# A change to a kernel

A Trainium2 kernel in Tile for eight cores. Each change is traced through the code before it is run; then its result is given, and at the end why.

## The inputs

From the reference program:

~~~python
D_MODEL = 1024
BATCH = 1
SEQ = 512
DEPTH = 2
HEAD_DIM = 64
A_GROUPS = 4
A_WIDTH = A_GROUPS * HEAD_DIM
A_CHUNK = 128
B_HEADS = 4
B_WIDTH = B_HEADS * HEAD_DIM
RET_CHUNK = 128
ROPE_BASE = 10000.0
C_HEADS = 8
C_KV_HEADS = 2
C_WIDTH = C_HEADS * HEAD_DIM
C_KV_WIDTH = C_KV_HEADS * HEAD_DIM
CMP_BLOCK = 32
CMP_STRIDE = 16
SEL_BLOCK = 64
N_SEL = 8
WINDOW = 512
Q_BLOCK = 128
D_MIX = A_WIDTH + B_WIDTH + C_WIDTH
IN_COLS = 2 * A_WIDTH + 4 * B_WIDTH + C_WIDTH + 6 * C_KV_WIDTH + 3 * C_HEADS
D_FF = 2816
CONV_WIDTH = 3
DN_ALPHA = (2 * DEPTH) ** 0.25
DN_BETA = (8 * DEPTH) ** -0.25
LN_EPS = 1e-5
NEG = -1e30
BIG = 1e30
kernel_name = 'hymba_style_gmlp_retnet_nsa_deepnorm_block'
_first_inputs = setup_float32
_narrow_inputs = setup_float32
~~~

The reference program's inputs, by name, type and shape, before any split over the cores:

~~~text
x: bfloat16 [1, 512, 1024]
c: bfloat16 [1, 1024]
w_ada: bfloat16 [2, 1024, 6144]
b_ada: bfloat16 [2, 6144]
w_in: bfloat16 [2, 1024, 2840]
a_ln_g: bfloat16 [2, 4, 64]
a_ln_b: bfloat16 [2, 4, 64]
a_ws: bfloat16 [2, 4, 128, 128]
a_bs: bfloat16 [2, 4, 128]
b_gn_g: bfloat16 [2, 4, 64]
b_gn_b: bfloat16 [2, 4, 64]
c_pos_k: bfloat16 [2, 32, 64]
c_w1_k: bfloat16 [2, 2048, 64]
c_w2_k: bfloat16 [2, 64, 64]
c_pos_v: bfloat16 [2, 32, 64]
c_w1_v: bfloat16 [2, 2048, 64]
c_w2_v: bfloat16 [2, 64, 64]
w_out: bfloat16 [2, 1024, 1024]
ln1_g: bfloat16 [2, 1024]
ln1_b: bfloat16 [2, 1024]
w_up: bfloat16 [2, 1024, 5632]
conv_w: bfloat16 [2, 3, 5632]
conv_b: bfloat16 [2, 5632]
w_down: bfloat16 [2, 2816, 1024]
ln2_g: bfloat16 [2, 1024]
ln2_b: bfloat16 [2, 1024]
~~~

## The kernel

This version passes the check below. Parts that the changes do not touch are left out, as marked.

~~~python
import numpy as np
import ml_dtypes
from contextlib import ExitStack
from concourse import mybir
import concourse.bass as bass
BF = mybir.dt.bfloat16
F32 = mybir.dt.float32
I32 = mybir.dt.int32
AF = mybir.ActivationFunctionType
OP = mybir.AluOpType
AX = mybir.AxisListType
ET = mybir.EngineType
GROUPS = [list(range(8))]
ALL = ("core_a", "core_b", "hbm")
ALPHA = float(4 ** 0.25)
EPS = 1e-5
NEG = -1e30
LNEXP = "natural_log_exp_and_others"
def input_shard_spec():
    return {"w_ada": (None, ALL, None), "c": (None, ALL)}
def _tables():
    p = np.arange(128)
# ... lines 23 to 59 left out
def kernel(tc, ins, outs):
# ... lines 61 to 66 left out
    NC = cst_np.shape[1]
    sp = nc.sync
    MM = nc.tensor.matmul
    SYNC = mybir.DependencyInfo(mybir.DependencyClass.Sync, mybir.DependencyReason.DATA)
    with ExitStack() as es:
        W = es.enter_context(tc.sbuf_pool(name="wts", bufs=1))
        A = es.enter_context(tc.sbuf_pool(name="act", bufs=1))
        PS = es.enter_context(tc.psum_pool(name="ps", bufs=8))
        es.enter_context(tc.manual_schedule(engines={ET.PE, ET.SP, ET.Pool}))
        def bank(name, shape=(128, 512), dt=F32):
            return PS.tile(list(shape), dt, name=name, tag="b")
        def bc(ap, n):
            return ap.unsqueeze(2).to_broadcast([ap.shape[0], ap.shape[1], n])
        def enter(outs):
            st = ExitStack()
            cc = st.enter_context(tc.collective(replica_groups=GROUPS, shared_outs=outs, sems=len(outs)))
            return cc, st
        def exchange(pairs, entry=None, **word):
            cc, st = entry or enter([p[0] for p in pairs])
            with st:
                incs = [cc.remote_dma_broadcast_einops(p[0], p[1], remote_sem=s, **(p[2] if len(p) > 2 else word)) for s, p in zip(cc.sems, pairs)]
                for s, p, inc in zip(cc.sems, pairs, incs):
                    cc.wait_inc(s, inc, acquire=[p[0]])
        c_t = W.tile([128, 1], BF, name="c_t")
        sp.dma_start(out=c_t[:], in_=ins["c"][0, :].unsqueeze(1))
        wada = [[W.tile([128, 2048], BF, name=f"wada{l}_{i}", tag=f"wada{i}") for i in range(3)] for l in range(2)]
        sp.dma_start(out=wada[0][0][:], in_=ins["w_ada"][0, :, 0:2048])
        vec = [(W.tile([48, 128], BF, name=f"vecb{l}"), W.tile([32, 128], BF, name=f"vecl{l}")) for l in range(2)]
        sp.dma_start(out=vec[0][0][:], in_=ins["b_ada"][0].rearrange("(m p) -> m p", p=128))
        cst = W.tile([128, NC], BF, name="cst")
        sp.dma_start(out=cst[:, 0:272], in_=cst_d[:, 0:272])
        x_t = W.tile([128, 4, 1024], BF, name="x_t", tag="wup", bufs=2)
# ... lines 99 to 101 left out
        pair = sp.snap(pid // 2)
        quad = sp.snap(pid // 4)
        xo_t = W.tile([64, 1024], BF, name="xo_t")
        flag = W.tile([128, 2], F32, name="flag")
        sp.dma_start(out=flag[:], in_=flag_d[bass.ds(pid * 128, 128), :])
        sp.dma_start(out=xo_t[:], in_=ins["x"][0, bass.ds(pid * 64, 64), :])
        def load_vec(l, q):
            loads = [lambda: q.dma_start(out=vec[l][0][:], in_=ins["b_ada"][l].rearrange("(m p) -> m p", p=128))]
            for i, nm in enumerate(("ln1_g", "ln1_b", "ln2_g", "ln2_b")):
                loads.append(lambda i=i, nm=nm: q.dma_start(out=vec[l][1][8 * i:8 * i + 8, :], in_=ins[nm][l].rearrange("(m p) -> m p", p=128)))
            return loads
        condf = W.tile([128, 1], F32, name="condf")
        nc.scalar.activation(condf[:], c_t[:], AF.Silu)
        zt = W.tile([128, 256], BF, name="zt")
# ... lines 116 to 118 left out
        def after(i, j):
            tc.add_manual_dep(i.ins, j.ins.name, SYNC, reason="pace")
        def bulk(out, in_, depth=4, gate=None):
            i = sp.dma_start(out=out, in_=in_)
            if gate is not None:
                after(i, gate)
            if len(chain) >= depth:
                after(i, chain[-depth])
            chain.append(i)
        NIN = 1280
# ... lines 129 to 133 left out
            def kv():
                for h in range(2):
                    bulk(w[:, 4 * h:4 * h + 4, 0:768], src[:, 4 * h:4 * h + 4, 2048:2816])
# ... lines 137 to 145 left out
            def tm_cols(gate=None):
                for i, off in enumerate((0, 256, 1024, 1280)):
                    bulk(w[:, :, 1024 + 64 * i:1088 + 64 * i], src[:, :, bass.ds(pair * 64 + off, 64)], gate=gate if i == 0 else None)
                    for _ in range(2):
                        if extra:
                            extra.pop(0)()
# ... lines 152 to 167 left out
        def load_w1(l, extra=(), gate=None):
            w = w1_t
            bulk(w[0:64, :, 0:64], ins["c_w1_k"][l].rearrange("(i d) e -> d i e", d=64), gate=gate)
            for _ in range(4):
                if extra:
                    extra.pop(0)()
            bulk(w[64:128, :, 64:128], ins["c_w1_v"][l].rearrange("(i d) e -> d i e", d=64))
            w1.append(w)
        def load_small(l):
            pos = W.tile([32, 128], BF, name=f"pos{l}")
            w2 = W.tile([128, 64], BF, name=f"w2_{l}")
            ws = W.tile([128, 128], BF, name=f"ws{l}")
            bs = W.tile([128, 1], BF, name=f"bs{l}")
            gb = W.tile([128, 4, 64], BF, name=f"gb{l}")
# ... lines 182 to 190 left out
        def load_cv(l):
            cv = W.tile([4, 704], BF, name=f"cvr{l}")
            small[l]["cv"] = cv
            loads = []
            for j in range(2):
                loads.append(lambda j=j: sp.dma_start(out=cv[0:3, 352 * j:352 * j + 352], in_=ins["conv_w"][l][:, bass.ds(pid * 352 + 2816 * j, 352)]))
                loads.append(lambda j=j: sp.dma_start(out=cv[3:4, 352 * j:352 * j + 352], in_=ins["conv_b"][l][bass.ds(pid * 352 + 2816 * j, 352)].unsqueeze(0)))
            return loads
        def load_wout(l, gate=None, extra=()):
            extra = list(extra)
            w = W.tile([128, 8, 1024], BF, name=f"wout{l}", tag="wout", bufs=2)
# ... lines 202 to 213 left out
        def load_wup(l, hs=(0, 1), gate=None):
            if 0 in hs:
                wup.append(W.tile([128, 8, 704], BF, name=f"wup{l}", tag="wup", bufs=2))
            w = wup[l]
            src = ins["w_up"][l].rearrange("(k p) c -> p k c", p=128)
            for h in hs:
                for j in range(2):
                    bulk(w[:, 4 * h:4 * h + 4, 352 * j:352 * j + 352], src[:, 4 * h:4 * h + 4, bass.ds(pid * 352 + 2816 * j, 352)], gate=gate)
                    gate = None
        def load_wdown(l, gate=None):
            w = W.tile([128, 3, 1024], BF, name=f"wdn{l}", tag="wdn")
            src = ins["w_down"][l]
            for j in range(3):
                n = 128 if j < 2 else 96
                bulk(w[0:n, j, :], src[bass.ds(pid * 352 + 128 * j, n), :], gate=gate if j == 0 else None)
            wdn.append(w)
        def load_wada(l, i, gate=None, extra=()):
            for h in range(2):
                bulk(wada[l][i][:, 1024 * h:1024 * h + 1024], ins["w_ada"][l, :, 2048 * i + 1024 * h:2048 * i + 1024 * h + 1024], gate=gate if h == 0 else None)
                for _ in range(2):
                    if extra:
                        extra.pop(0)()
        smalls = [load_small(l) for l in range(2)]
# ... lines 237 to 243 left out
        win_t = W.tile([128, 8, NIN], BF, name="win")
        w1_t = W.tile([128, 32, 128], BF, name="w1")
        t2 = W.tile([128, 512], BF, name="t2")
        t3 = W.tile([128, 512], BF, name="t3")
        va = W.tile([128, 4, 2, 65], BF, name="va")
        ones1k = W.tile([128, 128], BF, name="ones1k")
        nc.gpsimd.memset(ones1k[:], 1.0 / 1024)
        cmp_k = W.tile([128, 512], BF, name="cmp_k")
        qsel = W.tile([128, 4, 128], BF, name="qsel")
        kz = [W.tile([128, 128 if b == 0 else 512], BF, name=f"kz{b}") for b in range(3)]
        q = W.tile([128, 512], BF, name="q")
        gt = W.tile([128, 512], BF, name="gt")
        rr = [W.tile([128, 512], BF, name=f"rr{a}") for a in range(2)]
        pc = W.tile([128, 512], BF, name="pTc")
        vca = W.tile([128, 65], BF, name="vca")
        Y3 = W.tile([128, 4, 3, 128], BF, name="Y3")
        nc.gpsimd.memset(gt[:], 0.0)
        nc.gpsimd.memset(t2[0:64], 0.0)
        nc.gpsimd.memset(t3[0:64], 0.0)
        nc.gpsimd.memset(va[:, :, :, 64:65], 1.0)
        nc.gpsimd.memset(rr[0][0:64], 0.0)
        nc.gpsimd.memset(rr[1][0:64], 0.0)
        nc.gpsimd.memset(kz[0][0:64], 0.0)
        for b in range(3):
            nc.vector.tensor_copy(kz[b][64:128], cols[64:128, 4 + b:5 + b].to_broadcast([64, kz[b].shape[1]]))
        nc.vector.tensor_copy(qsel[64:128], bc(cols[64:128, 0:4], 128))
        nc.gpsimd.memset(cmp_k[:], 0.0)
        nc.gpsimd.memset(pc[:], 0.0)
        nc.gpsimd.memset(vca[:], 0.0)
        nc.gpsimd.memset(vca[0:32, 64:65], 1.0)
        rot = W.tile([128, 2048], BF, name="rot")
        cond = W.tile([128, 2], BF, name="cond")
        nc.vector.tensor_copy(cond[:, 0:1], condf[:])
        condlo = nc.vector.tensor_tensor(cond[:, 1:2], condf[:], cond[:, 0:1], op=OP.subtract)
        def warm(n, rhs):
            ps = bank("warm")
            for _ in range(n):
                MM(ps[:, 0:rhs.shape[-1]], zt[:, 0:128], rhs, start=True, stop=True)
# ... lines 282 to 285 left out
        dum = W.tile([128, 1], F32, name="dum")
        def preload(func, src):
            nc.scalar.activation(dum[0:1, :], src, func, scale=0.0)
        def zero(ps, n):
            MM(ps[:, 0:n], zt[:, 0:128], zt[:, 0:n], start=True, stop=False, skip_group_check=True)
        def ada_part(specs, n, name):
            ps = bank(f"ada_{name}")
            for i, (l, m) in enumerate(specs):
                mm = MM(ps[:, 2 * i:2 * i + 2], wada[l][m // 16][:, (m % 16) * 128:(m % 16 + 1) * 128], cond[:], start=True, stop=True)
            part = A.tile([128, n], F32, name=f"adap_{name}")
            mm = nc.vector.tensor_reduce(part[:], ps[:, 0:2 * n].rearrange("p (n t) -> p n t", t=2), AX.X, OP.add)
            def finish(reduce=True, allp=None):
                if allp is None:
                    allp = A.tile([128, 8, n], F32, name=f"adaa_{name}", tag="adaa")
                    exchange([(allp[:], part[:])], repeat="R p f -> S p R f")
                if not reduce:
                    return allp
                res = W.tile([128, n], F32, name=f"adar_{name}")
                nc.vector.tensor_reduce(res[:], allp[:].rearrange("p r f -> p f r"), AX.X, OP.add)
                return res
            finish.part = part
            return finish, mm
        mod = [W.tile([128, 48], F32, name=f"mod{l}") for l in range(2)]
# ... lines 309 to 312 left out
        def load_vecT(l):
            ps = bank(f"vecps{l}", (128, 1024), BF)
            MM(ps[:, 0:48], vec[l][0][:], ident[0:48, 0:48], is_transpose=True)
            v = W.tile([128, 80], F32, name=f"vecT{l}")
            nc.vector.tensor_copy(v[:, 0:48], ps[:, 0:48])
            vecT.append(v)
        def load_vecL(l):
            ps = bank(f"veclps{l}", (128, 1024), BF)
            MM(ps[:, 0:32], vec[l][1][:], ident[0:32, 0:32], is_transpose=True)
            nc.vector.tensor_copy(vecT[l][:, 48:80], ps[:, 0:32])
        hT = [A.tile([128, 2, 8, 64], BF, name=f"hT0{h}", tag=f"hT{h}") for h in range(4)]
# ... lines 324 to 331 left out
        sc1p = W.tile([128, 8], F32, name="sc1p")
# ... lines 333 to 339 left out
        xres = A.tile([128, 8, 64], F32, name="xres0", tag="xres", bufs=2)
        hx = A.tile([128, 8, 64], BF, name="hx", tag="pT10")
        def own0():
            ps = bank("xoT", (128, 1024), BF)
            for k in range(8):
                MM(ps[:, k * 64:(k + 1) * 64], xo_t[:, k * 128:(k + 1) * 128], ident[0:64, 0:64], is_transpose=True)
            v = ps[:, 0:512].rearrange("p (k t) -> p k t", k=8)
            t = A.tile([128, 8, 64], F32, name="hx32", tag="cv0", bufs=2)
            nc.vector.tensor_tensor(t[:], v, bc(sc1p[:], 64), op=OP.mult)
            nc.vector.tensor_tensor(hx[:], t[:], bc(mod[0][:, 0:8], 64), op=OP.add)
            return v
        load_win(0, gate0, smalls[0][1])
        def loads_0(gate):
            load_w1(0, (), gate)
            for f in small[0]["rest"]:
                f()
            extra = load_cv(0)
            for i in (1, 2):
                load_wada(0, i, extra=extra)
            load_wout(0)
            load_wup(0, (0,))
        def loads_1(gate):
            for i in range(3):
                load_wada(1, i, gate if i == 0 else None)
            load_wup(0, (1,))
        def loads_a(gate):
            load_wdown(0, gate)
            load_win(1, None, smalls[1][1])
            for f in load_cv(1):
                f()
        def loads_b(gate):
            load_wout(1, gate)
            load_wup(1)
            load_wdown(1)
        hflag = W.tile([128, 1], F32, name="hflag")
        def prep_pt(l):
            s = small[l]
            ps = bank(f"prept{l}", (128, 1024), BF)
            MM(ps[:, 0:32], s["pos"][:], ident[0:32, 0:32], is_transpose=True)
            posT = W.tile([128, 32], BF, name=f"posT{l}")
            nc.vector.tensor_copy(posT[:], ps[:, 0:32])
            s.update(posT=posT)
        def prep(l):
# ... lines 383 to 387 left out
            gbh = W.tile([128, 2, 64], BF, name=f"gbh{l}")
            nc.vector.tensor_scalar(gbh[:], s["gb"][:, 2:4, :], hflag[:, 0:1], None, op0=OP.mult)
            wsT = W.tile([128, 128], BF, name=f"wsT{l}")
            nc.vector.scalar_tensor_tensor(wsT[:], ps[:, 0:128], flag[:, 0:1], tril, op0=OP.mult, op1=OP.mult)
            bsf = W.tile([128, 1], F32, name=f"bsf{l}")
            nc.vector.tensor_tensor(bsf[:], s["bs"][:], flag[:, 0:1], op=OP.mult)
            s.update(wsT=wsT, bsf=bsf, gbh=gbh)
        def prep_pos(l):
            s = small[l]
            pb = bank(f"posb{l}")
            for i in range(32):
                MM(pb[:, 0:1], w1[l][:, i, :], s["posT"][:, i:i + 1], start=(i == 0), stop=(i == 31))
            posb = W.tile([128, 1], F32, name=f"posb{l}")
            nc.vector.tensor_copy(posb[:], pb[:, 0:1])
            s["posb"] = posb
        def prep_cv(l):
            s = small[l]
            ps = bank(f"prepc{l}", (128, 1024), BF)
            for j in range(6):
                o = 352 * (j // 3) + 128 * (j % 3)
                n = 128 if j % 3 < 2 else 96
                MM(ps[0:n, 4 * j:4 * j + 4], s["cv"][:, o:o + n], ident[0:4, 0:4], is_transpose=True)
            cvT = W.tile([128, 6, 4], F32, name=f"cvT{l}")
            v = ps[:, 0:24].rearrange("p (j f) -> p j f", j=6)
            nc.vector.tensor_copy(cvT[0:96], v[0:96])
            for j in (0, 3):
                nc.vector.tensor_copy(cvT[96:128, j:j + 2, :], v[96:128, j:j + 2, :])
            s["cvT"] = cvT
        def rsqrt_a(dst, src):
            nc.vector.tensor_scalar(dst, src, 0.0, EPS, op0=OP.max, op1=OP.add)
        def rsqrt_b(dst):
            nc.scalar.activation(dst, dst, AF.Ln)
            nc.scalar.activation(dst, dst, AF.Exp, scale=-0.5)
        kvt = {}
        kvx = []
        def pair_kv(l, engines):
            t = W.tile([128, 8, 2, 256], BF, name=f"kvx{l}", tag="wup", bufs=2)
            for i, o in enumerate((0, 128, 384, 640)):
                dst = t[:, :, i // 2].rearrange("p k (g a d) -> p k g a d", g=2, a=2)[:, :, :, i % 2]
                src = win[l][:, :, o:o + 128].rearrange("p k (g d) -> p k g d", g=2)
                e = engines[i % len(engines)]
                if e is nc.scalar:
                    e.activation(dst, src, AF.Copy)
                else:
                    e.tensor_copy(dst, src)
            kvx.append(t)
        def kv_outs():
            if not kvt.get("new"):
                kcvc = A.tile([128, 8, 64], BF, name="kcvc", tag="pT21")
                vsw = A.tile([128, 8, 64], BF, name="vsw", tag="pT11")
                kvt.update(kcvc=kcvc, vsw=vsw, new=True)
            return [kz[1][0:64].rearrange("p (r t) -> p r t", r=8), kz[2][0:64].rearrange("p (r t) -> p r t", r=8), kvt["kcvc"][:], kvt["vsw"][:]]
        def kv_own(l, hk):
            w = win[l]
            V, S = nc.vector, nc.scalar
            pa, pb_ = bank(f"kva{l}"), bank(f"kvb{l}")
            ko = [A.tile([64, 8, 64], BF, name=f"ko{b}", tag=f"pT1{2 + b}") for b in range(2)]
            co = [A.tile([128, 8, 64], BF, name=f"co{b}", tag=f"pT2{2 + b}") for b in range(2)]
            outs_ = kv_outs()
            def lhs(k, kind, g):
                if kind < 2:
                    o = 256 + 256 * kind + 64 * g
                    return w[:, k, o:o + 64]
                return kvx[l][:, k, kind - 2, 128 * g:128 * g + 128]
            zero(pa, 256)
            zero(pb_, 256)
            for kh in range(2):
                for kind in range(4):
                    for g in range(2):
                        o = 128 * (kind % 2) + 64 * g
                        dst = pa[0:64, o:o + 64] if kind < 2 else pb_[:, o:o + 64]
                        for k in range(4 * kh, 4 * kh + 4):
                            MM(dst, lhs(k, kind, g), hk(k), start=False, stop=(k == 7), skip_group_check=True)
            for b in range(2):
                def put(dst, ps):
                    p = dst.shape[0]
                    src = ps[0:p, 128 * b:128 * b + 128].rearrange("p (g t) -> p g t", g=2).unsqueeze(2).to_broadcast([p, 2, 4, 64])
                    return dst[:].rearrange("p (g r) t -> p g r t", g=2), src
                S.activation(*put(ko[b], pa), AF.Copy)
                last = V.tensor_copy(*put(co[b], pb_))
            a2a = dict(rearrange="R p S f -> S p R f")
            return [(o, i[:], a2a) for o, i in zip(outs_, (ko[0], ko[1], co[0], co[1]))], last
        def mixer(l, hT, mid, mid2):
            return mixer_body(l, hT, mid, mid2)
        def mixer_body(l, hT, mid, mid2):
            s = small[l]
            w = win[l]
            V, S = nc.vector, nc.scalar
            def rhs(k):
                return hT[k // 2][:, k % 2].rearrange("p r t -> p (r t)")
            def rotary1():
                ms = []
                for a, src in enumerate((t2, t3)):
                    m1 = A.tile([128, 512], BF, name=f"rm1{a}")
                    nc.gpsimd.tensor_tensor(m1[64:128], src[64:128], rot[64:128, 1024 * a:1024 * a + 512], op=OP.mult)
                    ms.append(m1)
                return ms
            def rotary2(ms):
                for a, src in enumerate((t2, t3)):
                    ps = bank(f"rot{l}_{a}")
                    MM(ps[:], perm, src[:], start=True, stop=True)
                    m2 = A.tile([128, 512], BF, name=f"rm2{a}")
                    V.tensor_tensor(m2[64:128], ps[64:128, :], rot[64:128, 1024 * a + 512:1024 * a + 1024], op=OP.mult)
                    nc.gpsimd.tensor_tensor(rr[a][64:128], ms[a][64:128], m2[64:128], op=OP.add)
# ... lines 492 to 517 left out
            zA = A.tile([128, 4, 128], F32, name="zA")
            vB = A.tile([128, 4, 64], BF, name="vB")
            thg = A.tile([128, 4, 64], F32, name="thg", tag="thg")
            sg = A.tile([128, 4, 64], BF, name="sg")
            stA = A.tile([128, 4, 6], F32, name="stA")
            mv = A.tile([128, 8, 2], F32, name="mv")
            def tm(t):
                ps = bank(f"TM{l}_{t}")
                for k in range(8):
                    lhs = hT[k // 2][:, k % 2, 2 * t:2 * t + 2, :].rearrange("p r t -> p (r t)")
                    MM(ps[:, 0:256], lhs, w[:, k, 1024:1280], start=(k == 0), stop=(k == 7))
                S.activation(zA[:, t, :], ps[:, 0:128], AF.Gelu_apprx_tanh)
                S.activation(thg[:, t, :], ps[:, 192:256], AF.Tanh, scale=0.5)
                S.activation(vB[:, t, :], ps[:, 128:192], AF.Copy)
                def post(first=True, second=True):
                    if first:
                        V.bn_stats(stA[:, t, :], zA[:, t, 64:128])
                    if second:
                        V.scalar_tensor_tensor(sg[:, t, :], thg[:, t, :], 1.0, ps[:, 192:256], op0=OP.add, op1=OP.mult)
                        V.bn_aggr(mv[:, t, :], stA[:, t, :])
                return post
            mst = A.tile([128, 4, 3], F32, name="mst")
            ks = kz
            def sq(i):
                n = (i + 1) * 128
                if i < 2:
                    ps = bank(f"sq{l}_{i}")
                    for b in (1, 2):
                        o = (b - 1) * n
                        MM(ps[:, o:o + n], q[:, i * 128:n], ks[b][:, 0:n], start=True, stop=False, skip_group_check=True)
                        MM(ps[:, o + i * 128:o + n], ident, mask_q, start=False, stop=True, skip_group_check=True)
                    V.tensor_reduce(mst[:, i, 1:3], ps[:, 0:2 * n].rearrange("p (b n) -> p b n", b=2), AX.X, OP.max)
                else:
                    for b in (1, 2):
                        ps = bank(f"sq{l}_{i}{b}")
                        MM(ps[:, 0:n], q[:, i * 128:n], ks[b][:, 0:n], start=True, stop=False, skip_group_check=True)
                        MM(ps[:, i * 128:n], ident, mask_q, start=False, stop=True, skip_group_check=True)
                        V.tensor_reduce(mst[:, i, b:b + 1], ps[:, 0:n], AX.X, OP.max)
            hidb = A.tile([128, 31], BF, name="hidb")
            def compress():
                hid = bank(f"hid{l}")
                for i in range(32):
                    MM(hid[:, 0:31], w1[l][:, i, :], kcvc[:, i:i + 481:16], start=(i == 0), stop=(i == 31))
                S.activation(hidb[:], hid[:, 0:31], AF.Gelu_apprx_tanh, bias=s["posb"][:, 0:1])
            def compress2():
                cps = bank(f"cps{l}")
                MM(cps[0:64, 0:31], s["w2"][0:64, :], hidb[0:64, :], start=True, stop=True)
                MM(cps[0:31, 64:128], hidb[64:128, :], s["w2"][64:128, :], start=True, stop=True)
                V.tensor_copy(kz[0][0:64, 0:31], cps[0:64, 0:31])
                V.tensor_copy(vca[0:31, 0:64], cps[0:31, 64:128])
            def scores_c():
                ps = bank(f"scq{l}")
                MM(ps[:, 0:128], ident, cmp_q, start=True, stop=False, skip_group_check=True)
                for i in range(4):
                    MM(ps[:, i * 32:(i + 1) * 32], q[:, i * 128:(i + 1) * 128], kz[0][:, 0:32], start=False, stop=True, skip_group_check=True)
                V.tensor_reduce(mst[:, :, 0], ps[:, 0:128].rearrange("p (t n) -> p t n", t=4), AX.X, OP.max)
            gat = A.tile([128, 4, 3], F32, name="gat")
            def gates():
                gps = bank(f"gps{l}")
                for i in range(4):
                    MM(gps[:, 3 * i:3 * i + 3], gt[:, i * 128:(i + 1) * 128], ident[:, 0:3], start=True, stop=True)
                S.activation(gat[:].rearrange("p t g -> p (t g)"), gps[:, 0:12], AF.Tanh, scale=0.5)
            def values():
                vps = bank(f"vps{l}", (128, 1024), BF)
                for t in range(4):
                    MM(vps[:, t * 128:(t + 1) * 128], vsw[:, t * 128:(t + 1) * 128], ident, is_transpose=True)
                S.activation(va[:, :, :, 0:64], vps[:, 0:512].rearrange("p (t b d) -> p t b d", t=4, b=2), AF.Copy)
            sB = []
            def scores_b():
                for j in range(4):
                    n = 512 - 128 * j
                    ps = bank(f"sB{l}_{j}")
                    MM(ps[:, 0:n], rr[1][:, j * 128:(j + 1) * 128], rr[0][:, j * 128:512], start=True, stop=True)
                    sB.append(ps)
            def scores_b2():
                for j in range(4):
                    n = 512 - 128 * j
                    t_ = A.tile([128, 512], BF, name=f"sB{j}")
                    V.tensor_tensor(t_[:, 0:128], sB[j][:, 0:128], tril, op=OP.mult)
                    if n > 128:
                        V.tensor_copy(t_[:, 128:n], sB[j][:, 128:n])
                    sB[j] = t_
            nm = A.tile([128, 12], BF, name="nm")
            def neg_max():
                V.tensor_scalar(nm[:], mst[:].rearrange("p i b -> p (i b)"), -1e25, -1.0, op0=OP.max, op1=OP.mult)
            def neg_max2():
                tp = bank(f"nmT{l}", (128, 1024), BF)
                MM(tp[64:76, 0:128], nm[:], ident, is_transpose=True)
                V.tensor_tensor(q[64:76].rearrange("p (i t) -> p i t", i=4), tp[64:76, 0:128].unsqueeze(1).to_broadcast([12, 4, 128]), qsel[64:76], op=OP.mult)
            if l == 0:
                m1 = rotary1()
                p0 = tm(0)
                p1 = tm(1)
                prep_pt(0)
                sq(0)
# ... lines 613 to 615 left out
                sq(2)
                p1()
                rotary2(m1)
                for f in load_vec(0, nc.gpsimd)[1:] + load_vec(1, nc.gpsimd) + smalls[1][0]:
                    f()
                sq(3)
                p2()
                values()
# ... lines 624 to 627 left out
                compress2()
            else:
                values()
                sq(0)
# ... lines 632 to 645 left out
            rsA = A.tile([128, 4], F32, name="rsA")
            scores_c()
            p3(second=False)
            neg_max()
            p3(first=False)
            S.preload_act_table_set(LNEXP)
            rsqrt_a(rsA[:], mv[:, 0:4, 1])
            rsqrt_b(rsA[:])
            scores_b()
            neg_max2()
            scores_b2()
            if l == 0:
                prep(0)
            V.tensor_scalar(gat[:], gat[:], 0.5, 0.5, op0=OP.mult, op1=OP.add)
            g = s["gb"]
            def par(t, i):
                return t[:, i, :].unsqueeze(1).to_broadcast([128, 4, 64])
            vn = A.tile([128, 4, 64], F32, name="vnA")
            vnb = A.tile([128, 4, 64], BF, name="vnbA")
            sgg = A.tile([128, 4, 64], BF, name="sgg")
            nc.gpsimd.tensor_tensor(vn[:], zA[:, :, 64:128], bc(mv[:, 0:4, 0], 64), op=OP.subtract)
            V.tensor_tensor(sgg[:], sg[:], par(s["gbh"], 0), op=OP.mult)
            V.tensor_tensor(Y3[:, :, 2, 64:128], sg[:], par(s["gbh"], 1), op=OP.mult)
            nc.gpsimd.tensor_tensor(vn[:], vn[:], bc(rsA[:], 64), op=OP.mult)
            nc.gpsimd.tensor_tensor(vnb[:], vn[:], par(g, 0), op=OP.mult)
            nc.gpsimd.tensor_tensor(vnb[:], vnb[:], par(g, 1), op=OP.add)
            pT = {}
            def sk(b, j):
                n = 512 - 128 * j
                ps = bank(f"sk{l}_{b}{j}")
                MM(ps[:, 0:n], kz[b][:, j * 128:(j + 1) * 128], q[:, j * 128:512], start=True, stop=False, skip_group_check=True)
                MM(ps[:, 0:128], ident, mask_k, start=False, stop=True, skip_group_check=True)
                t_ = A.tile([128, 512], BF, name=f"pT{b}{j}", tag=f"pT{b}{j}")
                S.activation(t_[:, 0:n], ps[:, 0:n], AF.Exp)
                pT[b, j] = t_
            sk(1, 0)
            sk(2, 0)
            ps = bank(f"skc{l}")
            MM(ps[:], kz[0][:], q[:], start=True, stop=False, skip_group_check=True)
            MM(ps[:], ident, cmp_k[:], start=False, stop=True, skip_group_check=True)
            S.activation(pc[0:32], ps[0:32, :], AF.Exp)
            sk(1, 1)
            ob = bank(f"oB{l}")
# ... lines 689 to 692 left out
            stB = A.tile([128, 4, 6], F32, name="stB")
            for t in range(4):
                V.bn_stats(stB[:, t, :], obv[:, t, :])
            for t in range(4):
                V.bn_aggr(mv[:, 4 + t, :], stB[:, t, :])
            rsB = A.tile([128, 4], F32, name="rsB")
            rsqrt_a(rsB[:], mv[:, 4:8, 1])
            sk(2, 1)
            mid()
            mid2()
            sk(1, 2)
            sk(2, 2)
            rsqrt_b(rsB[:])
            sk(1, 3)
            sk(2, 3)
            on = A.tile([128, 4, 64], F32, name="onB", tag="thg")
            onr = A.tile([128, 4, 64], BF, name="onr")
            V.tensor_tensor(on[:], obv, bc(mv[:, 4:8, 0], 64), op=OP.subtract)
            yr = A.tile([128, 8, 64], BF, name="yr")
            entry = enter([yr[:]])
            nc.gpsimd.tensor_tensor(onr[:], on[:], bc(rsB[:], 64), op=OP.mult)
            nc.gpsimd.tensor_tensor(Y3[:, :, 1, 64:128], onr[:], sgg[:], op=OP.mult)
            cg = A.tile([128, 4, 3], F32, name="cg")
            def pv(i2):
                po = bank(f"po{l}_{i2}")
                for ii in range(2):
                    i = 2 * i2 + ii
                    o = ii * 3 * 65
                    MM(po[:, o:o + 65], pc[:, i * 128:(i + 1) * 128], vca[:], start=True, stop=True)
                    for b in (1, 2):
                        o = (ii * 3 + b) * 65
                        for j in range(i + 1):
                            MM(po[:, o:o + 65], pT[b, j][:, (i - j) * 128:(i - j + 1) * 128], va[:, j, b - 1, :], start=(j == 0), stop=(j == i))
                return po
            def gate_c(i2, po):
                c = cg[:, 2 * i2:2 * i2 + 2]
                V.tensor_scalar(c, po[:, 0:390].rearrange("p (i b d) -> p i b d", i=2, b=3)[:, :, :, 64], 1e-30, None, op0=OP.max)
                V.reciprocal(c, c)
                V.tensor_tensor(c, c, gat[:, 2 * i2:2 * i2 + 2], op=OP.mult)
                V.tensor_tensor(Y3[:, 2 * i2:2 * i2 + 2].rearrange("p i b d -> p (i b) d")[:, :, 0:64],
                                po[:, 0:390].rearrange("p (i d) -> p i d", d=65)[:, :, 0:64],
                                bc(c.rearrange("p i b -> p (i b)"), 64), op=OP.mult)
            ps = bank(f"vs{l}")
            MM(ps[:, 0:256], s["wsT"][:], vnb[:].rearrange("p t d -> p (t d)"), start=True, stop=True)
            V.scalar_tensor_tensor(Y3[:, :, 0, 64:128], ps[:, 0:256].rearrange("p (t d) -> p t d", t=4), s["bsf"][:, 0:1], zA[:, :, 0:64], op0=OP.add, op1=OP.mult)
            pos = [pv(0), pv(1)]
            warm(4, pT[1, 3][:, 0:128])
            for i2 in range(2):
                gate_c(i2, pos[i2])
            yps = [bank(f"yT{l}_{h}") for h in range(2)]
            yT = A.tile([128, 8, 64], BF, name="yT")
            for i in range(4):
                h = i // 2
                c = slice((i % 2) * 128, (i % 2) * 128 + 128)
                for b in range(3):
                    mm = MM(yps[h][:, c], Y3[:, i, b, :], ident, start=(b == 0), stop=(b == 2))
            if l == 0:
                loads_1(mm)
            for h in range(2):
                S.copy(yT[:, 4 * h:4 * h + 4], yps[h][:, 0:256].rearrange("p (s t) -> p s t", s=4))
            warm(6, yT[:, 0:4].rearrange("p s t -> p (s t)"))
            exchange([(yr[:], yT[:])], entry, rearrange="R p S f -> S p R f")
            return yr
        def layer_norm(ps, xres, gate, G, Bv, nxt, name, gap=None):
            return layer_norm_body(ps, xres, gate, G, Bv, nxt, name, gap)
        def layer_norm_body(ps, xres, gate, G, Bv, nxt, name, gap):
            V, S = nc.vector, nc.scalar
            zz = A.tile([128, 8, 2, 64], BF, name="zz")
            st = bank(f"st{name}")
            for k2 in range(4):
                for k in (2 * k2, 2 * k2 + 1):
                    V.scalar_tensor_tensor(zz[:, k, 0, :], ps[k2][:, (k % 2) * 64:(k % 2) * 64 + 64], gate[:, k:k + 1], xres[:, k, :], op0=OP.mult, op1=OP.add)
                S.activation(zz[:, 2 * k2:2 * k2 + 2, 1, :], zz[:, 2 * k2:2 * k2 + 2, 0, :], AF.Square)
                for k in (2 * k2, 2 * k2 + 1):
                    MM(st[:, 0:128], ones1k, zz[:, k].rearrange("p a t -> p (a t)"), start=(k == 0), stop=(k == 7))
            msq = A.tile([128, 64], F32, name="lmsq")
            mean = A.tile([128, 64], F32, name="lmean")
            var = A.tile([128, 64], F32, name="lvar")
            rstd = A.tile([128, 64], F32, name="lrstd")
            S.activation(msq[:], st[:, 0:64], AF.Square)
            V.scalar_tensor_tensor(var[:], st[:, 64:128], EPS, msq[:], op0=OP.add, op1=OP.subtract)
            V.tensor_copy(mean[:], st[:, 0:64])
            V.tensor_scalar(var[:], var[:], EPS, None, op0=OP.max)
            S.activation(var[:], var[:], AF.Ln)
            S.activation(rstd[:], var[:], AF.Exp, scale=-0.5)
            if nxt is not None:
                preload(nxt, rstd[0:1, 0:1])
            def tb(ap, n=4):
                return ap.unsqueeze(1).to_broadcast([128, n, 64])
            zc = A.tile([128, 8, 64], BF, name="zc")
            zg = A.tile([128, 8, 64], BF, name="zg")
            hs = [A.tile([128, 4, 64], BF, name=f"h{h}") for h in range(2)]
            warm(6, zz[:, 0:4].rearrange("p k a t -> p (k a t)"))
            lo, hi = slice(0, 4), slice(4, 8)
            V.tensor_tensor(zc[:, lo], zz[:, lo, 0, :], tb(mean[:]), op=OP.subtract)
            nc.gpsimd.tensor_tensor(zc[:, hi], zz[:, hi, 0, :], tb(mean[:]), op=OP.subtract)
            V.tensor_tensor(zg[:, lo], zc[:, lo], G[:, lo], op=OP.mult)
            nc.gpsimd.tensor_tensor(zg[:, hi], zc[:, hi], G[:, hi], op=OP.mult)
            for h, ks in enumerate((lo, hi)):
                t = A.tile([128, 4, 64], BF, name=f"ht{h}")
                V.tensor_tensor(t[:], zg[:, ks], tb(rstd[:]), op=OP.mult)
                for a in (0, 2):
                    V.tensor_tensor(hs[h][:, a:a + 2], t[:, a:a + 2], Bv[:, ks][:, a:a + 2], op=OP.add)
            if gap is not None:
                gap()
            if name == "10":
                warm(8, hs[0][:].rearrange("p k t -> p (k t)"))
            elif name == "20":
                pass
            elif nxt is not None:
                warm(3, zc[:, 0:4].rearrange("p k t -> p (k t)"))
                warm(3, zc[:, 4:8].rearrange("p k t -> p (k t)"))
                warm(3, zg[:, 4:8].rearrange("p k t -> p (k t)"))
                warm(2, hs[0][:].rearrange("p k t -> p (k t)"))
                warm(4, hs[1][:].rearrange("p k t -> p (k t)"))
            return hs, zc, rstd
        def affine(dst, zc, rstd, G, Bv):
            nc.vector.tensor_tensor(dst[:], zc[:], rstd[:].unsqueeze(1).to_broadcast([128, 8, 64]), op=OP.mult)
            nc.vector.tensor_tensor(dst[:], dst[:], bc(G, 64), op=OP.mult)
            nc.vector.tensor_tensor(dst[:], dst[:], bc(Bv, 64), op=OP.add)
        def gather_tiles():
            return [A.tile([128, 2, 8, 64], BF, name=f"hTg{h}", tag=f"hT{h}") for h in range(4)]
        def gather_h(out, hs, more, entry):
            exchange([(out[h][:], hs[h // 2][:, 2 * (h % 2):2 * (h % 2) + 2]) for h in range(4)] + list(more), entry, repeat="R p k t -> S p k R t")
            return out
        def ffn(l, hT, begin, mid=None, mid2=None):
# ... lines 819 to 821 left out
            acts = [A.tile([128, 512], BF, name=f"act{j}", tag=f"sB{j}") for j in range(3)]
            tiles = [(u, j) for j in range(3) for u in range(2)]
            banks = {}
            def up(i, ks):
                u, j = tiles[i]
                n = 128 if j < 2 else 96
                if i not in banks:
                    banks[i] = bank(f"up{l}_{j}{u}")
                o = 352 * u + 128 * j
                for k in ks:
                    mm = MM(banks[i][0:n, :], w[:, k, o:o + n], hT[k // 2][:, k % 2].rearrange("p r t -> p (r t)"), start=(k == 0), stop=(k == 7))
                return mm
            res = {}
            def conv(i):
# ... lines 836 to 839 left out
                t_ = A.tile([128, 512], F32, name=f"cv{u}", bufs=2)
# ... lines 841 to 844 left out
                if u == 1:
                    sl = A.tile([128, 512], BF, name="sl", tag=f"pT{1 + j % 2}0")
# ... lines 847 to 865 left out
            part = [A.tile([128, 8, b - a, 64], BF, name=f"part{i}", tag="hT2" if i == 0 else f"part{i}") for i, (a, b) in enumerate(pieces)]
            pk = {}
            def down(k, js):
                if k not in pk:
                    pk[k] = bank(f"dn{l}_{k}")
                for j in js:
                    n = 128 if j < 2 else 96
                    mm = MM(pk[k][:], wd[0:n, j, k * 128:(k + 1) * 128], acts[j][0:n, :], start=(j == 0), stop=(j == 2))
                return mm
            def evac(k):
                i = [a <= k < b for a, b in pieces].index(True)
                dst = part[i][:, :, k - pieces[i][0], :]
                src = pk[k][:].rearrange("p (s t) -> p s t", s=8)
                if k in (0, 2, 4, 7):
                    nc.scalar.activation(dst, src, AF.Copy)
                else:
                    nc.vector.tensor_copy(dst, src)
# ... lines 883 to 890 left out
            rv = [A.tile([128, 8, b - a, 64], BF, name=f"rv{i}", tag=("hT0", "cv0", "cv1", "rv3", "rv4")[i], bufs=(1, 2, 2, 1, 1)[i]) for i, (a, b) in enumerate(pieces)]
# ... lines 892 to 904 left out
        def wide(v, name, act=False):
            t = W.tile([128, 8, 64], BF, name=f"w{name}")
            if act:
                nc.scalar.activation(t[:], bc(v, 64), AF.Copy)
            else:
                nc.gpsimd.tensor_copy(t[:], bc(v, 64))
            return t
        def combo(name, gcol, bcol, sc, sh, act=False):
            G = W.tile([128, 8], F32, name=f"G{name}")
            Bv = W.tile([128, 8], F32, name=f"B{name}")
            nc.vector.scalar_tensor_tensor(G[:], sc, 1.0, gcol, op0=OP.add, op1=OP.mult)
            nc.vector.scalar_tensor_tensor(Bv[:], sc, 1.0, bcol, op0=OP.add, op1=OP.mult)
            nc.vector.tensor_tensor(Bv[:], Bv[:], sh, op=OP.add)
            return wide(G[:], f"G{name}", act), wide(Bv[:], f"B{name}", act)
        def scaled(name, gcol, bcol):
            G = W.tile([128, 8], F32, name=f"sG{name}")
            Bv = W.tile([128, 8], F32, name=f"sB{name}")
            nc.vector.tensor_scalar(G[:], gcol, ALPHA, None, op0=OP.mult)
            nc.vector.tensor_scalar(Bv[:], bcol, ALPHA, None, op0=OP.mult)
            return G, Bv
        pvs = [dict() for _ in range(2)]
        def combos(l):
            v = vecT[l]
            m = mod[l]
            pvs[l]["h2"] = combo(f"h2{l}", v[:, 48:56], v[:, 56:64], m[:, 32:40], m[:, 24:32], l == 0)
            pvs[l]["x1"] = scaled(f"x1{l}", v[:, 48:56], v[:, 56:64])
        def mid0():
            load_vecL(0)
            fin, _ = ada_part([(0, m) for m in range(16, 48)], 32, "b")
            post.append(fin)
            prep_cv(0)
        def mid0x():
            post.append(post.pop()(False))
        def post0():
            allp = post.pop()
            r2 = W.tile([128, 32], F32, name="adar_b")
            nc.vector.tensor_reduce(r2[:], allp[:].rearrange("p r f -> p f r"), AX.X, OP.add)
            nc.vector.tensor_add(mod[0][:, 16:48], r2[:, 0:32], vecT[0][:, 16:48])
            combos(0)
        def gap1():
            load_vecT(1)
            load_vecL(1)
            fin, _ = ada_part([(1, m) for m in range(48)], 48, "c")
            post.append(fin)
        def post1():
            r3 = post.pop()(allp=allc[0])
            nc.vector.tensor_add(mod[1][:], r3[:], vecT[1][:, 0:48])
            pvs[0]["h1"] = combo("h1", vecT[0][:, 64:72], vecT[0][:, 72:80], mod[1][:, 8:16], mod[1][:, 0:8])
        def post1x():
            prep_pt(1)
            pair_kv(1, (nc.gpsimd,))
        def gap2():
            pvs[0]["x2"] = scaled("x2", vecT[0][:, 64:72], vecT[0][:, 72:80])
            combos(1)
            pvs[1]["out"] = (wide(vecT[1][:, 64:72], "go"), wide(vecT[1][:, 72:80], "bo"))
        def gap3():
            prep_pos(1)
            prep_cv(1)
            prep(1)
        post = []
        allc = []
        by_hand = ExitStack()
        by_hand.enter_context(tc.manual_schedule(engines={ET.DVE, ET.Activation}))
        for l in range(2):
            yr = mixer(l, hT, *((mid0, mid0x) if l == 0 else (lambda: None, lambda: None)))
            if l == 0:
                post0()
            ps = [bank(f"wo{l}_{h}") for h in range(4)]
            for k in range(8):
                for r in range(8):
                    MM(ps[k // 2][:, (k % 2) * 64:(k % 2 + 1) * 64], wout[l][:, r, k * 128:(k + 1) * 128], yr[:, r, :], start=(r == 0), stop=(r == 7))
            hT = gather_tiles()
            outs_ = [t[:] for t in hT]
            if l == 0:
                allc.append(A.tile([128, 8, 48], F32, name="adaa_c", tag="adaa"))
                outs_.append(allc[0][:])
            entry = enter(outs_)
            hs, zc, rstd = layer_norm(ps, xres, mod[l][:, 16:24], *pvs[l]["h2"], AF.Silu, f"1{l}", gap1 if l == 0 else None)
            gather_h(hT, hs, [(allc[0][:], post[-1].part[:], dict(repeat="R p f -> S p R f"))] if l == 0 else (), entry)
            xres = A.tile([128, 8, 64], F32, name="xres", tag="xres", bufs=2)
            affine(xres, zc, rstd, pvs[l]["x1"][0][:], pvs[l]["x1"][1][:])
            ps = ffn(l, hT, loads_a if l == 0 else (lambda mm: None), *((post1, post1x) if l == 0 else ()))
            if l == 0:
                hT = gather_tiles()
                entry = enter([t[:] for t in hT] + kv_outs())
                hs, zc, rstd = layer_norm(ps, xres, mod[l][:, 40:48], *pvs[0]["h1"], AF.Gelu_apprx_tanh, f"2{l}", gap3)
                more, _ = kv_own(1, lambda k: hs[k // 4][:, k % 4, :])
                gather_h(hT, hs, more, entry)
                xres = A.tile([128, 8, 64], F32, name="xres", tag="xres", bufs=2)
                affine(xres, zc, rstd, pvs[0]["x2"][0][:], pvs[0]["x2"][1][:])
            else:
                og = [W.tile([64, 8, 256], BF, name=f"og{h}", tag=("wout", "wout", "wup", "wup")[h], bufs=2) for h in range(4)]
                os_ = []
                entry = enter([o[:] for o in og])
                hs, zc, rstd = layer_norm(ps, xres, mod[l][:, 40:48], *pvs[1]["out"], None, f"2{l}")
                for h in range(4):
# ... lines 1001 to 1003 left out
                    o = A.tile([64, 256], BF, name=f"o_own{h}")
# ... lines 1005 to 1014 left out
~~~

## The check

Each version is built for the chip and then run in the instruction-level simulator with its race detector on. The run must end, and the outputs must be finite and agree with the reference within bounds. A version can fail by a data race, a semaphore race, a deadlock, NaN or inf, wrong values, a read of memory that it has not written, or a refusal by the build. The simulator fills memory that was never written with NaN and refuses most reads of bytes that still belong to an earlier tile. Tile gives a tile its slot at its first write; tiles of one tag take their slots in the order in which the code first writes them, while other ready work may be reordered; a deadlock over slots is found when the kernel is built.

## Change 1, to the kernel above

~~~diff
--- before.py
+++ after.py
@@ -413,11 +413,8 @@
             for j in (0, 3):
                 nc.vector.tensor_copy(cvT[96:128, j:j + 2, :], v[96:128, j:j + 2, :])
             s["cvT"] = cvT
-        def rsqrt_a(dst, src):
-            nc.vector.tensor_scalar(dst, src, 0.0, EPS, op0=OP.max, op1=OP.add)
-        def rsqrt_b(dst):
-            nc.scalar.activation(dst, dst, AF.Ln)
-            nc.scalar.activation(dst, dst, AF.Exp, scale=-0.5)
+        def rsqrt(dst, src):
+            nc.gpsimd.tensor_scalar(dst, src, EPS, -0.5, op0=OP.add, op1=OP.pow)
         kvt = {}
         kvx = []
         def pair_kv(l, engines):
@@ -467,9 +464,7 @@
                 last = V.tensor_copy(*put(co[b], pb_))
             a2a = dict(rearrange="R p S f -> S p R f")
             return [(o, i[:], a2a) for o, i in zip(outs_, (ko[0], ko[1], co[0], co[1]))], last
-        def mixer(l, hT, mid, mid2):
-            return mixer_body(l, hT, mid, mid2)
-        def mixer_body(l, hT, mid, mid2):
+        def mixer(l, hT, mid):
             s = small[l]
             w = win[l]
             V, S = nc.vector, nc.scalar
@@ -606,6 +601,8 @@
                 V.tensor_tensor(q[64:76].rearrange("p (i t) -> p i t", i=4), tp[64:76, 0:128].unsqueeze(1).to_broadcast([12, 4, 128]), qsel[64:76], op=OP.mult)
             if l == 0:
                 m1 = rotary1()
+                for f in load_vec(0, nc.gpsimd)[1:] + load_vec(1, nc.gpsimd):
+                    f()
                 p0 = tm(0)
                 p1 = tm(1)
                 prep_pt(0)
@@ -616,8 +613,6 @@
                 sq(2)
                 p1()
                 rotary2(m1)
-                for f in load_vec(0, nc.gpsimd)[1:] + load_vec(1, nc.gpsimd) + smalls[1][0]:
-                    f()
                 sq(3)
                 p2()
                 values()
@@ -649,8 +644,7 @@
             neg_max()
             p3(first=False)
             S.preload_act_table_set(LNEXP)
-            rsqrt_a(rsA[:], mv[:, 0:4, 1])
-            rsqrt_b(rsA[:])
+            rsqrt(rsA[:], mv[:, 0:4, 1])
             scores_b()
             neg_max2()
             scores_b2()
@@ -696,20 +690,16 @@
             for t in range(4):
                 V.bn_aggr(mv[:, 4 + t, :], stB[:, t, :])
             rsB = A.tile([128, 4], F32, name="rsB")
-            rsqrt_a(rsB[:], mv[:, 4:8, 1])
+            rsqrt(rsB[:], mv[:, 4:8, 1])
             sk(2, 1)
             mid()
-            mid2()
             sk(1, 2)
             sk(2, 2)
-            rsqrt_b(rsB[:])
             sk(1, 3)
             sk(2, 3)
             on = A.tile([128, 4, 64], F32, name="onB", tag="thg")
             onr = A.tile([128, 4, 64], BF, name="onr")
             V.tensor_tensor(on[:], obv, bc(mv[:, 4:8, 0], 64), op=OP.subtract)
-            yr = A.tile([128, 8, 64], BF, name="yr")
-            entry = enter([yr[:]])
             nc.gpsimd.tensor_tensor(onr[:], on[:], bc(rsB[:], 64), op=OP.mult)
             nc.gpsimd.tensor_tensor(Y3[:, :, 1, 64:128], onr[:], sgg[:], op=OP.mult)
             cg = A.tile([128, 4, 3], F32, name="cg")
@@ -724,21 +714,35 @@
                         for j in range(i + 1):
                             MM(po[:, o:o + 65], pT[b, j][:, (i - j) * 128:(i - j + 1) * 128], va[:, j, b - 1, :], start=(j == 0), stop=(j == i))
                 return po
-            def gate_c(i2, po):
+            def den(i2, po):
+                d = po[:, 0:390].rearrange("p (i b d) -> p i b d", i=2, b=3)[:, :, :, 64]
                 c = cg[:, 2 * i2:2 * i2 + 2]
-                V.tensor_scalar(c, po[:, 0:390].rearrange("p (i b d) -> p i b d", i=2, b=3)[:, :, :, 64], 1e-30, None, op0=OP.max)
-                V.reciprocal(c, c)
-                V.tensor_tensor(c, c, gat[:, 2 * i2:2 * i2 + 2], op=OP.mult)
-                V.tensor_tensor(Y3[:, 2 * i2:2 * i2 + 2].rearrange("p i b d -> p (i b) d")[:, :, 0:64],
-                                po[:, 0:390].rearrange("p (i d) -> p i d", d=65)[:, :, 0:64],
-                                bc(c.rearrange("p i b -> p (i b)"), 64), op=OP.mult)
-            ps = bank(f"vs{l}")
-            MM(ps[:, 0:256], s["wsT"][:], vnb[:].rearrange("p t d -> p (t d)"), start=True, stop=True)
-            V.scalar_tensor_tensor(Y3[:, :, 0, 64:128], ps[:, 0:256].rearrange("p (t d) -> p t d", t=4), s["bsf"][:, 0:1], zA[:, :, 0:64], op0=OP.add, op1=OP.mult)
+                V.tensor_scalar(c, d, 1e-30, None, op0=OP.max)
+                V.tensor_tensor(c, gat[:, 2 * i2:2 * i2 + 2], c, op=OP.divide)
+            def gate_s(i, po):
+                for b in range(3):
+                    o = (i % 2 * 3 + b) * 65
+                    S.activation(Y3[:, i, b, 0:64], po[:, o:o + 64], AF.Copy, scale=cg[:, i, b:b + 1])
+            def gate_v(i, po):
+                o = i % 2 * 195
+                V.tensor_tensor(Y3[:, i, :, 0:64], po[:, o:o + 195].rearrange("p (b d) -> p b d", d=65)[:, :, 0:64], bc(cg[:, i], 64), op=OP.mult)
+            vs = bank(f"vs{l}")
+            MM(vs[:, 0:256], s["wsT"][:], vnb[:].rearrange("p t d -> p (t d)"), start=True, stop=True)
             pos = [pv(0), pv(1)]
             warm(4, pT[1, 3][:, 0:128])
-            for i2 in range(2):
-                gate_c(i2, pos[i2])
+            den(0, pos[0])
+            gate_s(0, pos[0])
+            gate_s(1, pos[0])
+            V.scalar_tensor_tensor(Y3[:, :, 0, 64:128], vs[:, 0:256].rearrange("p (t d) -> p t d", t=4), s["bsf"][:, 0:1], zA[:, :, 0:64], op0=OP.add, op1=OP.mult)
+            den(1, pos[1])
+            gate_v(3, pos[1])
+            gate_s(2, pos[1])
+            yr = A.tile([128, 8, 64], BF, name="yr")
+            outs_ = [yr[:]]
+            if l == 0:
+                allc.append(A.tile([128, 8, 32], F32, name="adaa_b", tag="adaa"))
+                outs_.append(allc[0][:])
+            entry = enter(outs_)
             yps = [bank(f"yT{l}_{h}") for h in range(2)]
             yT = A.tile([128, 8, 64], BF, name="yT")
             for i in range(4):
@@ -748,10 +752,10 @@
                     mm = MM(yps[h][:, c], Y3[:, i, b, :], ident, start=(b == 0), stop=(b == 2))
             if l == 0:
                 loads_1(mm)
-            for h in range(2):
-                S.copy(yT[:, 4 * h:4 * h + 4], yps[h][:, 0:256].rearrange("p (s t) -> p s t", s=4))
+            S.copy(yT[:, 0:4], yps[0][:, 0:256].rearrange("p (s t) -> p s t", s=4))
+            V.tensor_copy(yT[:, 4:8], yps[1][:, 0:256].rearrange("p (s t) -> p s t", s=4))
             warm(6, yT[:, 0:4].rearrange("p s t -> p (s t)"))
-            exchange([(yr[:], yT[:])], entry, rearrange="R p S f -> S p R f")
+            exchange([(yr[:], yT[:])] + ([(allc[0][:], post[-1].part[:], dict(repeat="R p f -> S p R f"))] if l == 0 else []), entry, rearrange="R p S f -> S p R f")
             return yr
         def layer_norm(ps, xres, gate, G, Bv, nxt, name, gap=None):
             return layer_norm_body(ps, xres, gate, G, Bv, nxt, name, gap)
@@ -933,10 +937,9 @@
             fin, _ = ada_part([(0, m) for m in range(16, 48)], 32, "b")
             post.append(fin)
             prep_cv(0)
-        def mid0x():
-            post.append(post.pop()(False))
         def post0():
-            allp = post.pop()
+            post.pop()
+            allp = allc.pop()
             r2 = W.tile([128, 32], F32, name="adar_b")
             nc.vector.tensor_reduce(r2[:], allp[:].rearrange("p r f -> p f r"), AX.X, OP.add)
             nc.vector.tensor_add(mod[0][:, 16:48], r2[:, 0:32], vecT[0][:, 16:48])
@@ -966,7 +969,7 @@
         by_hand = ExitStack()
         by_hand.enter_context(tc.manual_schedule(engines={ET.DVE, ET.Activation}))
         for l in range(2):
-            yr = mixer(l, hT, *((mid0, mid0x) if l == 0 else (lambda: None, lambda: None)))
+            yr = mixer(l, hT, *((mid0,) if l == 0 else (lambda: None,)))
             if l == 0:
                 post0()
             ps = [bank(f"wo{l}_{h}") for h in range(4)]
@@ -981,6 +984,9 @@
             entry = enter(outs_)
             hs, zc, rstd = layer_norm(ps, xres, mod[l][:, 16:24], *pvs[l]["h2"], AF.Silu, f"1{l}", gap1 if l == 0 else None)
             gather_h(hT, hs, [(allc[0][:], post[-1].part[:], dict(repeat="R p f -> S p R f"))] if l == 0 else (), entry)
+            if l == 0:
+                for f in smalls[1][0]:
+                    f()
             xres = A.tile([128, 8, 64], F32, name="xres", tag="xres", bufs=2)
             affine(xres, zc, rstd, pvs[l]["x1"][0][:], pvs[l]["x1"][1][:])
             ps = ffn(l, hT, loads_a if l == 0 else (lambda mm: None), *((post1, post1x) if l == 0 else ()))
~~~

### Trace

1. Hunks in order.
- `rsqrt_a`/`rsqrt_b` (DVE plus ACT) become one Pool `tensor_scalar` with add and pow.
- `mixer_body` is merged into `mixer`, and `mid2` is gone.
- The `load_vec` DMAs on Pool move to just after `rotary1`; `smalls[1][0]` leaves the mixer.
- The two rsqrt call sites change (`rsA`, `rsB`).
- `yr` and its `enter` move down past the gating.
- `gate_c` is replaced by `den`, `gate_s` (ACT) and `gate_v` (DVE); bank `vs` is read later.
- Layer 0 adds `adaa_b`, tag `adaa`, to the `yr` exchange.
- The `yT` copies are split between ACT and DVE.
- `mid0x` is removed; `post0` pops `post` and `allc`.
- `smalls[1][0]` is called after the layer-0 `gather_h`.

2. Is `nc.gpsimd.tensor_scalar(dst, src, EPS, -0.5, op0=OP.add, op1=OP.pow)` legal? `src` is `mv[:, 0:4, 1]` or `mv[:, 4:8, 1]`, and `dst` is `rsA` or `rsB`. All are SBUF tiles of pool `A`, so the PSUM rule for GpSimd is not touched. Both scalars are immediates and the dtype is fp32. Whether Pool takes pow, the Trainium skill does not say; no printed line refuses it.
The removed `max 0` guarded against negative input. A variance from `bn_aggr` is not negative, and EPS = 1e-5 is added, so the base is positive. The value is (var+EPS)^-0.5, the same function as exp(-0.5 ln). No NaN arises here.

3. Order around the new Pool instructions. `rsA`: `p3(first=False)` writes `mv[:,3,:]` on DVE and the other rows come earlier. Pool then runs `rsqrt(rsA)`, then `vn` subtract, then `vn` times `rsA`. Pool-to-Pool reads stay in the same partitions, and Tile tracks RAW on `rsA` anyway. `rsB`: the four `bn_aggr` writes to `mv[:,4+t,:]` precede it in the code; `onr` on Pool reads it later. Each read has a tracked writer.
Pool is under manual order. Does a Pool instruction now wait on something later in Pool's queue? `rsqrt(rsB)` waits on DVE's `bn_aggr`, which waits on `obv` from PE. Earlier Pool work (`vnb`) depends only on `zA`, `mv`, `rsA` and `gb`. No cycle is formed.

4. Moved loads. `load_vec(0, nc.gpsimd)[1:]` writes `vec[0][1]`, read by `load_vecL(0)` in `mid0`, later in the code. `load_vec(1, ...)` writes `vec[1]`, read in `gap1`. Both writes precede the reads. The four slices cover rows 0 to 31, so the 32-row transpose reads written bytes.
`smalls[1][0]` is now called after the layer-0 `gather_h`. Printed readers of `small[1]` are `prep_pt(1)` through `post1x` inside `ffn(0)`, `prep_pos(1)`/`prep_cv(1)`/`prep(1)` in `gap3`, mixer 1 and `ffn(1)`. All are written later than the new call. `load_small` is partly left out; the printed readers close this.

5. Removed names. `rsqrt_a`, `rsqrt_b`, `mixer_body` and `mid0x` have no remaining printed use. The call is `mixer(l, hT, *((mid0,) ...))`, three arguments for `mixer(l, hT, mid)`. Inside `mixer`, does `post[-1]` mean the list? `def post(...)` is local to `tm`, so `post` in `mixer` resolves to the outer list. `mid0` appended `fin`, which carries `fin.part`, shape [128, 32].

6. The merged exchange. Layer 0: `outs_ = [yr, allc[0]]`, hence two semaphores; `pairs` has two members, so `zip` leaves none unmatched. Pair 0 has length 2 and takes `rearrange`; pair 1 carries `repeat="R p f -> S p R f"`, with [128, 32] giving [128, 8, 32], the shape of `adaa_b`. Layer 1: one and one. Both `wait_inc` calls acquire their own output.
`part` is written by the DVE reduction in `mid0`, before the send.

7. Life of tag `adaa`. Any earlier holder was reduced during startup. `adaa_b` is appended in mixer 0, then `post0` does `post.pop()`, `allp = allc.pop()` and reduces into `r2[128,32]`. `allc` is empty again; the later append makes `adaa_c` `allc[0]`, used by `gather_h` and `post1`. `adaa_b`'s only reader precedes `adaa_c`'s `enter`. `post` is empty before `gap1` appends, so `post1` pops the right closure.
`yr` in layer 1 reuses the slot after the layer-0 `wo` matmuls, which precede it in the code and are tracked.

8. Gating by hand. `den(0)` reads `po` columns 64, 129, ..., 389 into `cg[:,0:2]`, a [128,2,3] block, clamps, then writes `gat / c` elementwise. It equals the old reciprocal times `gat`. Operands have equal shapes and one quadrant start.
`gate_s(0)`: o = 0, 65, 130. `gate_s(1)`: 195, 260, 325. `gate_s(2)` on `pos[1]`: 0, 65, 130. `gate_v(3)`: o = 195, slice 195:390 as 3 by 65, first 64 columns, times `bc(cg[:,3],64)` of [128,3,64]. Each of i = 0..3 is written once, each b once, so `Y3[..., 0:64]` is complete. Scale is a [128,1] fp32 SBUF operand, which the Trainium skill's ScalarE page allows as a pointer scale; Copy's own operand handling is named but not limited there.

9. PSUM collisions: can ACT `gate_s(2)` and DVE `gate_v(3)` read `pos[1]` together? The PSUM page of the Trainium skill counts two readers in one bank and quadrant as a collision. Tile's tracker serializes any same-bank pair of two engines within a tensor, and `pos[1]` is one tile, so `gate_s(2)` follows `gate_v(3)`. For `pos[0]`, `gate_s` already waits for `cg` from `den(0)`. `yps[0]` (ACT) and `yps[1]` (DVE) are separate banks.

10. Bank slots with `vs` held longer. PE order: vs, po0, po1, warm, yT0, yT1: six of eight slots. DVE frees `vs` after `den(0)`, which needs only po0. PE's `yps` needs Y3 and thus that DVE read, and no instruction before the `vs` read needs `yps`. Earlier `sk` banks are freed by exps already ahead in ACT's queue, and `ob` by `on`. No cycle.

11. The Y3 halves: `[:, :, 0, 64:128]` by DVE from `vs`, `[..., 1, 64:128]` by Pool, `[..., 2, 64:128]` by DVE earlier. All precede the `yps` matmuls. `yT` halves 0:4 and 4:8 are disjoint, and together cover what the send reads.

12. Weighing: no fault was followed to a failure. The riskiest new access is the `adaa_b` reception merged into the `yr` collective, closed by `cc.wait_inc(s, inc, acquire=[p[0]])` and by `allp = allc.pop()` restoring the list. What remains is the builder's acceptance of Pool pow, DVE divide and Copy with a pointer scale, against which no line speaks. The forecast is a pass.

Verdict before the run: it passes the check (chance of passing: 77 in 100).

### Result

The version was refused by the build.

~~~text
AssertionError: tensor_scalar on nc.gpsimd: op0=add and op1=pow must each be one of bypass, add, subtract, mult, max, min, is_equal, is_gt, is_ge, is_le, is_lt, the Pool engine's TENSOR_SCALAR op set (neuron-cc: NCC_IXCG966 "Instruction engine check failed (Pool)"; a bit-vector op pair is a Vector-engine-only form there, NCC_IBIR766). not_equal and the bit-vector ops run on nc.vector.tensor_scalar; divide, pow, mod and abs_max on neither engine's tensor_scalar
~~~

## Trying a fix

The message refuses `nc.gpsimd.tensor_scalar` with op0=add and op1=pow: pow is outside Pool's op set, and divide, pow, mod and abs_max are on neither engine's `tensor_scalar`. The change brought this in with the one line of `rsqrt`, called for `rsA` and `rsB`, so moving it to `nc.vector` would not help. Step 2 left this acceptance open. A repair must supply (var + EPS)^-0.5 from accepted operations: the removed DVE max/add, then ScalarE Ln and Exp with scale -0.5, whose set `LNEXP` is preloaded before the first call. Mending the helper covers both calls. `den` has a likely sibling: `OP.divide`, in a `tensor_tensor` that the message does not judge. The reciprocal and multiply of the passing version replace it, in `den`'s new place.

~~~diff
--- before.py
+++ after.py
@@ -415,5 +415,7 @@
             s["cvT"] = cvT
         def rsqrt(dst, src):
-            nc.gpsimd.tensor_scalar(dst, src, EPS, -0.5, op0=OP.add, op1=OP.pow)
+            nc.vector.tensor_scalar(dst, src, 0.0, EPS, op0=OP.max, op1=OP.add)
+            nc.scalar.activation(dst, dst, AF.Ln)
+            nc.scalar.activation(dst, dst, AF.Exp, scale=-0.5)
         kvt = {}
         kvx = []
@@ -719,5 +721,6 @@
                 c = cg[:, 2 * i2:2 * i2 + 2]
                 V.tensor_scalar(c, d, 1e-30, None, op0=OP.max)
-                V.tensor_tensor(c, gat[:, 2 * i2:2 * i2 + 2], c, op=OP.divide)
+                V.reciprocal(c, c)
+                V.tensor_tensor(c, c, gat[:, 2 * i2:2 * i2 + 2], op=OP.mult)
             def gate_s(i, po):
                 for b in range(3):
~~~

No pow or divide remains in the printed code, and every replacement passed before in this kernel. The new risk is order: ScalarE's Ln for `rsB` now stands before the exp of `sk(2, 1)` and waits for DVE's `bn_aggr`, whose bank `ob` PE fills earlier, so no cycle forms. No tile is added. The build stopped early, so the merged exchange, the moved loads and the pointer-scaled Copy in `gate_s` are still unproven; they carry most of the doubt. Chance of passing: 80 in 100.

The patched version passed the check.

The run confirms that `rsqrt` without `pow` is accepted and that the rest of the change, merged exchange and moved loads included, passes the check as a whole; the patched version was not run on a chip. The patch cures the fault. It gives up the root on Pool, and `den`'s single divide, though no run showed that `OP.divide` in a `tensor_tensor` is refused.

## Why change 1 failed

The build decides the case when the instruction is built: each ALU op of `nc.gpsimd.tensor_scalar` must be in the Pool engine's op set for that instruction, and the message names no operand shape, dtype or memory that would admit `pow`. Before the change nothing tested that rule for a power: `rsqrt_a` used only `max` and `add` on DVE, and `rsqrt_b` left the root to `AF.Ln` and `AF.Exp`.

On a chip. The build refuses this version, so no program exists and nothing reaches a chip.

The trace in hindsight. Step 2 reached the deciding line and let it go. It asked whether the instruction is legal, checked SBUF, dtype and the sign of the base, then took "no printed line refuses it" as permission. The exact op set appears only in the message, but the code gave a warning: Pool's printed arithmetic in the passing kernel is `tensor_tensor` with `mult`, `add` and `subtract`, and no printed line there uses `OP.pow`. Step 12 did list "Pool pow" as open, yet the chance given was 77.

Step 8 looked at the division in `den` only for its value, its operands' shapes and their start quadrant, not for whether DVE takes the op; step 12 then left it open. Whether the build takes `OP.divide` in a `tensor_tensor` is not shown: the refused build stopped at the Pool line, and the patched version uses `V.reciprocal` and a `mult` in its place.

To carry over. When a change gives an instruction an ALU op that the passing kernel does not use with that instruction on that engine, treat the op's place in the op set as an open risk; on `nc.gpsimd.tensor_scalar` the message admits `add` and refuses `pow`.
